# A change to a kernel

A Trainium2 kernel in raw Bass. Each change is traced through the code before it is run; then its result is given, and at the end why.

## The inputs

From the reference program:

~~~python
D_MODEL = 1024
BATCH = 1
SEQ = 256
DEPTH = 2
D_FF = 2816
NORM_EPS = 1e-6
LRU_WIDTH = 512
LRU_HEADS = 8
LRU_HEAD_DIM = LRU_WIDTH // LRU_HEADS
LRU_CONV_WIDTH = 4
LRU_C = 8.0
MLA_HEADS = 8
QK_NOPE_DIM = 64
QK_ROPE_DIM = 32
V_HEAD_DIM = 64
Q_LORA_RANK = 384
KV_LORA_RANK = 256
ROPE_THETA = 10000.0
Q_BLOCK = 128
CONV_CH = 512
CONV_WIDTH = 31
N_BRANCH = 3
IN_A = 2 * LRU_WIDTH
IN_B = Q_LORA_RANK + KV_LORA_RANK + QK_ROPE_DIM
IN_C = 2 * CONV_CH
IN_G = N_BRANCH * D_MODEL
D_IN = IN_A + IN_B + IN_C + IN_G
MAX_POS_OFFSET = 4096
HEAD_DIM = 64
FOX_HEADS = 4
NSA_HEADS = 8
NSA_KV_GROUPS = 2
DIL_HEADS = 4
MIX_WIDTH = (FOX_HEADS + NSA_HEADS + DIL_HEADS) * HEAD_DIM
DIL_PATTERNS = ((128, 1), (512, 4), (2048, 16))
ROPE_THETA_2 = 500000.0
ROPE_DIM = HEAD_DIM // 4
CMP_BLOCK = 32
CMP_STRIDE = 16
CMP_HIDDEN = 4 * HEAD_DIM
SEL_BLOCK = 64
SEL_TOPK = 16
NSA_WINDOW = 512
CONV_WIDTH_2 = 3
RMS_EPS = 1e-6
NEG_INF = -1e30
FORCE_SCORE = 1e9
N_IN = sum(IN_SPLITS)
def setup_inputs(seed=0):
    out = dict(first_inputs(seed))
    for name, value in second_inputs(seed + 1).items():
        if name != "x":
            out[name + "_2"] = value
    return out
def setup_inputs(seed=0):
    import zlib
    import numpy as np
    out = dict(_drawn_inputs(seed))
    spreads = {}
    factors = {'ffn1_norm': 3.328,
     'lru_b_gate': 32.303,
     'q_norm': 8.0,
     'kv_norm': 5.043,
     'conv_ln_g': 2.842,
     'ffn2_norm': 3.959,
     'b_nsa_gate_2': 8.0,
     'cmp_pos_k_2': 4.987,
     'conv_b_2': 4.937,
     'conv_ln_b': 5.925,
     'conv_b_out': 3.657}
    for name, (base, spread) in spreads.items():
        noise = np.random.default_rng([zlib.crc32(name.encode()), seed]).standard_normal(out[name].shape)
        drawn = base * np.exp(spread * noise) if base else spread * noise
        out[name] = __import__('jax').numpy.asarray(drawn.astype(out[name].dtype))
    for name, factor in factors.items():
        out[name] = (out[name] * factor).astype(out[name].dtype)
    return out
~~~

## The kernel

This version passes the check below. Parts that the changes do not touch are left out, as marked.

~~~python
import concourse.bass as bass
from concourse import mybir
from contextlib import ExitStack
import numpy as np
F32 = mybir.dt.float32
F32R = mybir.dt.float32r
I32 = mybir.dt.int32
ACT = mybir.ActivationFunctionType
ALU = mybir.AluOpType
AX = mybir.AxisListType
T = 256
P = 128
D = 1024
KT = D // P
DEPTH = 2
FF = 2816
FT = FF // P
# ... lines 18 to 21 left out
AHEAD = 3
EPS = 1e-6
# ... lines 24 to 40 left out
QKV_HEADS, NOPE, ROPE, VD = 8, 64, 32, 64
MLA_SCALE = (NOPE + ROPE) ** -0.5
CONV_TAPS, LRU_TAPS = 31, 4
def columns(fields):
    at, out = 0, {}
    for name, n in fields:
        out[name] = at
        at += n
    return out, at
# ... lines 50 to 68 stand in the diff
            s.append(("stat_mu", 0))
        if u == LN_AFTER:
            s.append(("stat_ln", 0))
    return s + [("C", t) for t in range(8)] + [("O", i) for i in range(5)]
# ... lines 73 to 80 stand in the diff
class Groups:
    def __init__(self, steps, freer=FREER, fixed=FIXED_BANK):
        self.mark, self.bank, self.freer = {}, {}, {}
        marks = 0
        self.freed_until, main, last, self.before = {"a": 0, "v": 0}, 0, {}, {}
        for kind, i in steps:
# ... lines 87 to 108 left out
        self.marks, self.last = marks, last
class Signal:
    def __init__(self, sem, per, ahead=0):
        self.sem, self.per, self.ahead = sem, per, ahead
# ... lines 113 to 120 left out
    last = {("lr", 0): ("li", 1), ("uq", 0): ("uq", 1), ("uq", 2): ("uq", 3), ("uk", 0): ("uv", 1)}
# ... lines 122 to 126 left out
FOX_HEADS, NSA_HEADS, DIL_HEADS, HD = 4, 8, 4, 64
GROUPS = 2
ATTN_SCALE = HD ** -0.5
CMP_BLOCK, CMP_STRIDE = 32, 16
N_CMP = (T - CMP_BLOCK) // CMP_STRIDE + 1
SLOT = 16
DIL_PATTERNS = ((128, 1), (512, 4), (2048, 16))
ROPE2_HALF = 8
# ... lines 135 to 179 left out
    out += [mark["up0", j] for j in range(FT)]
    return out + [mark["down0", t] - 1 + half for t in range(KT) for half in range(2)]
# ... lines 182 to 188 stand in the diff
        def sbuf(name, shape, dt=F32, stack=ctx):
            return stack.enter_context(nc.sbuf_tensor(name, shape, dt))
# ... lines 191 to 196 left out
        const = sbuf("const", [P, NCONST])
        vec = sbuf("vec", [P, NVEC])
        scr = sbuf("scr", [P, KT, T])
        sq = sbuf("sq", [P, 2, T])
# ... lines 201 to 206 stand in the diff
        eps_col = const[:, CONST["eps"]:CONST["eps"] + 1]
        tiny_col = const[:, CONST["tiny"]:CONST["tiny"] + 1]
        with ExitStack() as phase:
            hid_hi = sbuf("hid_hi", [P, FT, T], F32R, phase)
            hid_lo = sbuf("hid_lo", [P, FT, T], F32R, phase)
            silu = sbuf("silu", [P, 2, T], F32, phase)
            hid = sbuf("hid", [P, 2, T], F32, phase)
# ... lines 214 to 250 left out
        lat_acc = q1[:, 6:8].rearrange("p a t -> p (a t)")
        ratio = pad_r[:, :, LRU_TAPS - 1:]
# ... lines 253 to 260 stand in the diff
            h1 = sbuf("h1", [P, 4, 2 * SLOT], F32, phase)
            h_rep = sbuf("h_rep", [P, 2, 4, 2 * SLOT], F32, phase)
# ... lines 263 to 281 left out
        banks = [ctx.enter_context(nc.psum_tensor(f"bank{b}", [P, 512], F32)) for b in range(8)]
        def col(name, n=0, at=VEC1, rows=slice(0, P)):
            return vec[rows, at[name] + n:at[name] + n + 1]
        def signal(name, per=0, ahead=0):
            return Signal(ctx.enter_context(nc.semaphore(name)), per, ahead)
# ... lines 287 to 292 left out
        class Work:
# ... lines 294 to 298 left out
            def out(self, group):
                return banks[self.g.bank[group]]
            def done(self, layer, group, more=0):
                return self.done_sem(layer, self.g.mark[group] + more)
            def bank_free(self, layer, group):
                before = self.g.before[group]
                wrapped = before is None
                before = before or self.g.last[self.g.bank[group]]
                who, n = self.g.freer[before]
                s = self.freed[who]
                return s(layer, n - s.per) if wrapped else s(layer, n)
            def wait_banks_free(self, pe, layer, groups, taken=()):
# ... lines 311 to 319 left out
                for who, n in latest.items():
                    pe.wait_ge(*self.freed[who](layer, n))
            def freed_sem(self, group):
                return self.freed[self.g.freer[group][0]].sem
# ... lines 324 to 327 left out
        first = Stream("1", UNITS1, used_marks1(work1.g.mark))
        consts_in = signal("consts_in")
# ... lines 330 to 337 stand in the diff
                self.sq_ready = signal(f"sq_ready_{tag}", norms * KT)
                self.sq_summed = signal(f"sq_summed_{tag}", norms * KT, ahead=1)
# ... lines 340 to 347 left out
        vec_full = signal("vec_full", 16)
        vec_free = signal("vec_free", 2, ahead=1)
# ... lines 350 to 386 left out
        o_hi_ready = signal("o_hi_ready", 4)
# ... lines 388 to 396 stand in the diff
        x_new = signal("x_new", 2 * KT)
        rotated = signal("rotated", 6)
# ... lines 399 to 419 left out
        hid2_made = signal("hid2_made", FT)
        silu2_ready = signal("silu2_ready", FT)
        hid2_hi_ready = signal("hid2_hi_ready", FT)
        hid2_ready = signal("hid2_ready", FT)
        def load_unit(sp, st, l, s, src, more=0):
# ... lines 425 to 427 left out
        def split_hi(act, st, work, l, s, more=0, half=0, floor=0):
            n, before = st.units[s] * P, s - SPLIT_SLOTS
            act.wait_ge(*st.raw_full[s % RAW_SLOTS](l, half * 16 + 16 * (s // RAW_SLOTS + 1)))
            if before >= 0 or floor:
                act.wait_ge(*work.done_sem(l, more + max(st.used[before] if before >= 0 else 0, floor)))
            else:
                act.wait_ge(*work.done_sem(l, st.used[before] - work.g.marks))
            act.activation(w_hi[:, s % SPLIT_SLOTS, 0:n], raw[:, s % RAW_SLOTS, 0:n], ACT.Copy).then_inc(st.hi_ready.sem, 1)
        def split_lo(dve, st, l, s, more=0):
            n = st.units[s] * P
            dve.wait_ge(*st.hi_ready(l, more + (s + 1)))
            dve.tensor_tensor(w_lo[:, s % SPLIT_SLOTS, 0:n], raw[:, s % RAW_SLOTS, 0:n],
                              w_hi[:, s % SPLIT_SLOTS, 0:n].bitcast(F32), ALU.subtract).then_inc(st.lo_ready.sem, 1)
        class Splitter:
            def __init__(self, one, units):
                self.one, self.next, self.units = one, 0, units
            def until(self, s):
                while self.next <= min(s, self.units - 1):
                    self.one(self.next)
                    self.next += 1
# ... lines 448 to 453 left out
        def first_products(pe, nm, l, m, outs):
            for k in range(KT):
                pe.wait_ge(*nm.h_hi_ready(l, KT * m + k + 1))
# ... lines 457 to 460 left out
            for k in range(KT):
                pe.wait_ge(*nm.h_ready(l, KT * m + k + 1))
# ... lines 463 to 471 left out
        def norm_pe(pe, work, nm, l, n):
            pe.wait_ge(*nm.sq_summed(l, KT * n + KT))
            pe.wait_ge(*work.bank_free(l, ("stat", n)))
            out = work.out(("stat", n))[:, 0:T]
# ... lines 476 to 481 stand in the diff
            act.activation(std[:], work.out(("stat", n))[:, 0:T], ACT.Ln, scale=1.0 / D, bias=eps_col)
            act.drain().then_inc(work.freed_sem(("stat", n)), 1)
            act.activation(std[:], std[:], ACT.Exp, scale=-0.5).then_inc(nm.std_ready.sem, 1)
        def norm_act_split(act, nm, l, m):
            for t in range(KT):
                act.wait_ge(*nm.normed(l, KT * m + t + 1))
                act.activation(h_hi[:, t], scr[:, t], ACT.Copy).then_inc(nm.h_hi_ready.sem, 1)
        def norm_dve(dve, nm, l, n, m, gains):
            dve.wait_ge(*nm.std_ready(l, n + 1))
            for t in range(KT):
                dve.scalar_tensor_tensor(scr[:, t], x[:, t], gains(t), std[:], ALU.mult, ALU.mult).then_inc(nm.normed.sem, 1)
            for t in range(KT):
                dve.wait_ge(*nm.h_hi_ready(l, KT * m + t + 1))
                dve.tensor_tensor(h_lo[:, t], scr[:, t], h_hi[:, t].bitcast(F32), ALU.subtract).then_inc(nm.h_ready.sem, 1)
        def square(act, nm, l, k, src, parity):
            act.wait_ge(*nm.sq_summed(l, k - 2))
            act.activation(sq[:, parity], src, ACT.Square).then_inc(nm.sq_ready.sem, 1)
        def sum_squares(pool, nm, l, first_k):
            pool.drain()
            pool.wait_ge(*nm.sq_ready(l, first_k + 1))
            pool.tensor_tensor(acc[:], sq[:, 0], sq[:, 1], ALU.add).then_inc(nm.sq_summed.sem, 2)
            for t in range(2, KT - 1):
                pool.drain()
                pool.wait_ge(*nm.sq_ready(l, first_k + t))
                pool.tensor_tensor(acc[:], acc[:], sq[:, t % 2], ALU.add).then_inc(nm.sq_summed.sem, 2 if t == KT - 2 else 1)
# ... lines 507 to 543 left out
        def ffn_act(act, l, w, at, n, split):
            up, down, st, work = f"up{w}", f"down{w}", first, work1
            def gated(j, more, parity, split_next):
                bank = banks[j % 4]
                act.wait_ge(*work.done(l, (up, 0), more + j))
                act.activation(silu[:, parity], bank[:, 0:T], ACT.Silu).then_inc(silu_ready.sem, 1)
                split_next()
                act.wait_ge(*work.taken(l, (up, 0), more + j))
                act.activation(hid_hi[:, more + j], hid[:, parity], ACT.Copy).then_inc(hid_hi_ready.sem, 1)
            floor = work.g.mark[up, 0] - 1
# ... lines 554 to 573 left out
        def ffn_dve(dve, l, w, at, n, split):
            up, down, st, work = f"up{w}", f"down{w}", first, work1
            def gated(j, more, parity, split_next):
                bank = banks[j % 4]
                dve.wait_ge(*silu_ready(l, more + (w * FT + j + 1)))
                dve.tensor_tensor(hid[:, parity], silu[:, parity], bank[:, T:2 * T], ALU.mult).then_inc(work.freed["v"].sem, 1)
                split_next()
                dve.wait_ge(*hid_hi_ready(l, more + (w * FT + j + 1)))
                dve.tensor_tensor(hid_lo[:, more + j], hid[:, parity], hid_hi[:, more + j].bitcast(F32),
                                  ALU.subtract).then_inc(hid_ready.sem, 1)
# ... lines 584 to 619 left out
        def values_pe(pe, out, v, probs_t, parity, start=True):
# ... lines 621 to 638 left out
        def softmax_dve_sums(dve, row, parity, ready, signal_, gates=None):
            dve.wait_ge(*ready)
            inv = row[:, 8 * parity + 4:8 * parity + 6]
# ... lines 642 to 646 left out
        def softmax_act_norm(act, probs, row, parity, ready, signal_):
            act.wait_ge(*ready)
            act.activation(probs[:, parity, 0:P], probs[:, parity, 0:P], ACT.Identity,
                           scale=row[:, 8 * parity + 4:8 * parity + 5])
            act.activation(probs[:, parity, P:384], probs[:, parity, P:384], ACT.Identity,
                           scale=row[:, 8 * parity + 5:8 * parity + 6]).then_inc(signal_.sem, 1)
# ... lines 653 to 753 left out
        def mixer1_act(act, l, split):
            st, work = first, work1
            for kind, i in EVAC1:
# ... lines 757 to 765 left out
                if kind == "pb":
                    act.wait_ge(*work.done(l, g))
                    for half in range(2):
                        t, src = 2 * i + half, out[:, half * T:half * T + T]
# ... lines 770 to 858 left out
                elif kind == "stat_ln":
# ... lines 860 to 869 left out
                    act.activation(cv_hi[:], conv[:], ACT.Copy).then_inc(cv_hi_ready.sem, 1)
# ... lines 871 to 877 left out
        def log1p_series(dve, e, out, s, s2):
# ... lines 879 to 887 left out
            for n in (13, 11, 9, 7, 5, 3, 1):
# ... lines 889 to 891 left out
                dve.tensor_scalar(out, out, 1.0 / n, None, ALU.add)
            dve.drain()
            dve.tensor_tensor(out, out, s, ALU.mult)
# ... lines 895 to 907 stand in the diff
                        else:
                            last = dve.scalar_tensor_tensor(conv[:, t], glu[:, t, j:j + T], w, conv[:, t], ALU.mult, ALU.add)
                        if j == CONV_TAPS - 1 and t == 3:
# ... lines 911 to 915 left out
            def convolve(n):
                for _ in range(n):
                    next(tap, None)
            for kind, i in EVAC1:
# ... lines 920 to 951 left out
                elif g == ("li", 1):
                    dve.wait_ge(*decay_ready(l, 1))
                    dve.tensor_tensor(r_g[:], ratio, r_g[:], ALU.subtract).then_inc(ratio_ready.sem, 1)
# ... lines 955 to 964 left out
                elif kind == "stat_lat":
# ... lines 966 to 972 left out
                    dve.tensor_tensor(lat_lo[:], lat[:], lat_hi[:].bitcast(F32), ALU.subtract).then_inc(lat_split.sem, 1)
                    dve.wait_ge(*ya_hi_ready(l, 1))
                    dve.tensor_tensor(ya_lo[:], xa[:], ya_hi[:].bitcast(F32), ALU.subtract).then_inc(ya_split.sem, 1)
                elif kind == "pc":
                    dve.wait_ge(*sig_ready(l, i + 1))
                    dve.scalar_tensor_tensor(glu[:, i, CONV_TAPS - 1:], out[:, 0:T], col("b_pc", i), gate[:, i % 2],
                                             ALU.add, ALU.mult).then_inc(work.freed_sem(g), 1)
# ... lines 980 to 985 stand in the diff
                    dve.wait_ge(*q_nope_ready(l, i + 1))
# ... lines 987 to 992 left out
                    dve.tensor_tensor(q1[64:96, 2 * i:2 * i + 2], a, b, ALU.add).then_inc(q_ready.sem, 1)
# ... lines 994 to 1002 left out
                elif kind == "V":
                    dve.wait_ge(*o_hi_ready(l, i + 1))
                    dve.tensor_tensor(o1_lo[:, i], out[:, 0:T], o1_hi[:, i].bitcast(F32), ALU.subtract).then_inc(work.freed_sem(g), 1)
# ... lines 1006 to 1053 left out
        def c2(name, n=0, rows=slice(0, P), width=1):
            return const2[rows, CONST2[name] + n:CONST2[name] + n + width]
        def v2(name, n=0, rows=slice(0, P), width=1):
            return vec[rows, bass.ds(n + VEC2[name], width)]
# ... lines 1058 to 1173 left out
        def mixer2_act(act, l, split):
            st, work = second, work2
            for kind, i in STEPS2:
# ... lines 1177 to 1204 left out
                elif kind == "vb":
                    act.activation(v2b[:, i], out[:, 0:VB_COLS], ACT.Copy).then_inc(work.freed_sem(g), 1)
# ... lines 1207 to 1211 left out
                elif kind == "c2":
                    act.activation(v_cmp[:], out[:, P:P + HD], ACT.Copy)
                    act.activation(k_cmp[0:64, 0:SLOT], out[0:64, 0:SLOT], ACT.Copy)
                    act.activation(k_cmp[64:P, SLOT:2 * SLOT], out[64:P, 0:SLOT], ACT.Copy).then_inc(work.freed_sem(g), 1)
                    act.wait_ge(*forget_abs(l, 1))
                    act.activation(decay[:, 2], decay[:, 1], ACT.Exp, scale=-1.0).then_inc(forget_exp.sem, 1)
# ... lines 1218 to 1220 left out
                elif kind == "TC":
                    act.activation(p_cmp_t[:], out[:, 0:T], ACT.Copy).then_inc(work.freed_sem(g), 1)
# ... lines 1223 to 1225 left out
                elif kind == "T":
                    if i >= 2:
                        act.wait_ge(*work.done(l, ("W" if i - 2 in LAST_OF_TILE else "V", i - 2)))
                    act.activation(probs_t2[:, i % 2, :], out[:, 0:384], ACT.Copy).then_inc(work.freed_sem(g), 1)
                elif kind == "W":
                    act.activation(o2_hi[:, tile_of(i)], out[:, 0:T], ACT.Copy).then_inc(o2_hi_ready.sem, 1)
                elif kind == "O":
# ... lines 1233 to 1239 stand in the diff
            dve.memset(k_cmp[:], 0.0)
            dve.memset(win[:], 0.0).then_inc(win_cleared.sem, 1)
            for kind, i in STEPS2:
# ... lines 1243 to 1246 left out
                if kind == "R":
# ... lines 1248 to 1254 left out
                    dve.tensor_tensor(rot, out[:, 0:width].rearrange("p (a t) -> p a t", t=T), wide(sin2), ALU.mult).then_inc(work.freed_sem(g), 1)
                    dve.tensor_tensor(part, part, wide(cos2), ALU.mult)
                    dve.drain()
                    dve.tensor_tensor(part, part, rot, ALU.add).then_inc(rotated.sem, 1)
                    if i == 1:
# ... lines 1260 to 1265 left out
                        dve.tensor_tensor(win_lo[:], win[:], win_hi[:].bitcast(F32), ALU.subtract).then_inc(win_split.sem, 1)
# ... lines 1267 to 1291 left out
                elif kind == "SC":
# ... lines 1293 to 1295 left out
                    src = out[:, 0:2 * NSA_HEADS * SLOT].rearrange("p (h n) -> p h n", n=SLOT)
# ... lines 1297 to 1306 left out
                        dve.tensor_tensor(per_q(p_cmp, q), per_q(p_cmp, q), mask("cmp_keep", q), ALU.mult)
# ... lines 1308 to 1335 left out
                elif kind == "W":
                    n = TILE_DONE.index(i)
# ... lines 1338 to 1382 stand in the diff
                        split_hi(act, st, work, l, base + 2 * g + e, it * 4, it * 2)
                    output(g, it * 2)
            split.next = base + 12
            split.until(base + 2 * 7)
            output(6, 0)
            output(7, 0)
# ... lines 1389 to 1396 stand in the diff
                        part = into[:, parity, back:T]
                        last = dve.scalar_tensor_tensor(part, out[:, half * T:half * T + T - back], wcol(more + j, half, 2 - back),
                                                        part, ALU.mult, ALU.add)
                    if back == 1:
# ... lines 1401 to 1417 stand in the diff
                    split_lo(dve, st, l, base + u, it * 4)
            split.next = base + 12
            split.until(len(st.units) - 1)
        MAGIC = 1.5 * 2 ** 23
        def rotary_dve(dve, table, pos, whole, freq, phase, done):
            dve.tensor_scalar(table, pos, freq, None, ALU.mult)
            dve.drain()
            dve.tensor_scalar(whole, table, phase, 1.0 / TWO_PI, ALU.add, ALU.mult)
            dve.drain()
            dve.tensor_scalar(whole, whole, MAGIC, None, ALU.add)
            dve.drain()
            dve.tensor_scalar(whole, whole, -MAGIC, None, ALU.add)
            for part in (6.28125, 0.0019350051879882812, 3.019915981956753e-07):
                dve.drain()
                dve.scalar_tensor_tensor(table, whole, -part, table, ALU.mult, ALU.add)
            dve.drain()
            dve.tensor_scalar(table, table, phase, 3.1415925, ALU.add, ALU.min)
# ... lines 1435 to 1442 stand in the diff
        def stream(w, units, at, l, count=1):
            start = sum(units[:at]) * BLOCK
            n = units[at] * BLOCK
            view = w[l, start:start + n * count].rearrange("(u p n) -> u p n", p=P, n=units[at] * P)
            return view
# ... lines 1448 to 1456 stand in the diff
                for at in (0, FFN1_AT):
                    if at:
                        for s in range(MIX1_AT, FFN1_AT):
# ... lines 1460 to 1468 stand in the diff
                sp.wait_ge(*vec2_free(l, 0))
                sp.dma_start(vec[:, 0:NVEC2], io["vec2"][l]).then_inc(vec2_full.sem, 16)
                for s in range(FFN2_AT):
                    load_unit(sp, second, l, s, stream(io["w2"], UNITS2, s, l)[0])
# ... lines 1473 to 1484 stand in the diff
                norm_pe(pe, work1, n1, l, 1)
                mixer1_pe(pe, l)
                norm_pe(pe, work1, n1, l, 2)
# ... lines 1488 to 1513 stand in the diff
                ffn_act(act, l, 0, 0, 0, split)
                norm_act_root(act, work1, n1, l, 1)
# ... lines 1516 to 1547 stand in the diff
                return lambda s: split_lo(dve, first, l, s)
# ... lines 1549 to 1594 stand in the diff
            with pool.Fori(0, DEPTH) as l:
                sum_squares(pool, n1, l, KT + 1)
# ... lines 1597 to 1605 stand in the diff
    return w.reshape(k // P, P, c).transpose(1, 0, 2).reshape(P, -1)
def unit(*parts):
    return np.concatenate(parts, axis=1).ravel()
# ... lines 1609 to 1620 left out
def mixer1_units(i, l):
    w = i["w_in"][l]
    pa, pb, pc, pg = np.split(w, [1024, 1696, 2720], axis=1)
    key = np.concatenate([np.zeros((D, 64), w.dtype), pe_swapped(pb[:, 640:672])], axis=1)
    lat = np.concatenate([pb[:, 0:640], key], axis=1)
    uq = i["w_uq"][l].reshape(384, QKV_HEADS, NOPE + ROPE)
    uq = np.concatenate([uq[..., :NOPE], pe_swapped(uq[..., NOPE:])], axis=-1)
    ukv = i["w_ukv"][l].reshape(256, QKV_HEADS, NOPE + VD)
    uk = np.ascontiguousarray(ukv[..., :NOPE]).reshape(256, -1)
    uv = np.ascontiguousarray(ukv[..., NOPE:]).reshape(256, -1)
# ... lines 1631 to 1639 left out
    for kind, n in UNIT_ORDER1:
# ... lines 1641 to 1652 left out
        elif kind in branches:
# ... lines 1654 to 1661 left out
    return np.stack([np.concatenate(units) for units in layers])
# ... lines 1663 to 1680 left out
def causal_bias():
    q, k = np.arange(P)[:, None], np.arange(P)[None, :]
    tri = np.where(k <= q, 0.0, MASKED)
    return np.concatenate([tri, np.zeros((P, P)), tri], axis=1)
def const_of(i):
    freq, phase = np.zeros((P, 1)), np.zeros((P, 1))
# ... lines 1687 to 1694 stand in the diff
def mixer2_units(i, l):
    names = ("fq", "fk", "fv", "ff", "nq", "kc", "vc", "ks", "vs", "kw", "vw", "ng", "dq", "dk", "dv")
# ... lines 1697 to 1707 left out
    for kind, n in UNIT_ORDER2:
        if kind == "f":
            out.append(tiles_of(tiles, F_TILES[n]))
        elif kind in ("va", "vb"):
# ... lines 1712 to 1719 left out
def vec2_of(i, l):
    pos = lambda a: a.reshape(16, 2 * HD).T
    by = dict(norm0=cols(i["attn_pre_norm_2"][l]), norm1=cols(i["attn_post_norm_2"][l]), norm2=cols(i["ffn_pre_norm_2"][l]),
              norm3=cols(i["ffn_post_norm_2"][l]),
# ... lines 1724 to 1730 left out
def const2_of():
# ... lines 1732 to 1744 left out
    n = np.arange(SLOT)
    keep = np.stack([(n[None] < N_CMP) & (n[None] * CMP_STRIDE + CMP_BLOCK - 1 <= (p + P * half)[:, None]) for half in range(2)], axis=1)
# ... lines 1747 to 1758 stand in the diff
    from concourse.bass_utils import run_bass_kernel_spmd as run
    i = {name: np.asarray(a) for name, a in i.items()}
# ... lines 1761 to 1773 left out
    io = {n: nc.dram_tensor("in_" + n, a.shape, mybir.dt.from_np(a.dtype), kind="ExternalInput").ap() for n, a in arrays.items()}
    io["out"] = nc.dram_tensor("out", (P, KT * T), F32, kind="ExternalOutput").ap()
# ... lines 1776 to 1779 left out
~~~

## The check

Each version is built for the chip and then run in the instruction-level simulator with its race detector on. The run must end, and the outputs must be finite and agree with the reference within bounds. A version can fail by a data race, a semaphore race, a deadlock, NaN or inf, wrong values, a read of memory that it has not written, or a refusal by the build. The simulator fills memory that was never written with NaN and refuses most reads of bytes that still belong to an earlier tile.

## Change 1, to the kernel above

~~~diff
--- before.py
+++ after.py
@@ -50,19 +50,22 @@
 VEC1, NVEC1 = columns([("norm0", 8), ("norm1", 8), ("norm2", 8), ("b_pb", 6), ("b_pc", 8), ("b_pa", 8), ("b_gate", 24),
                        ("lru_w", 16), ("lru_b", 4), ("lru_br", 4), ("lru_bi", 4), ("lam", 4), ("q_norm", 3),
                        ("kv_norm", 2), ("dw_w", 4 * CONV_TAPS), ("dw_b", 4), ("ln_g", 4), ("ln_b", 4), ("b_pw", 8)])
-CONST, NCONST = columns([("ones", P), ("ident", P), ("causal", 384), ("freq1", 1), ("phase1", 1), ("eps", 1), ("tiny", 1), ("final", 8)])
+CONST, NCONST = columns([("ones", P), ("ident", P), ("causal", 384), ("freq1", 1), ("phase1", 1), ("eps", 1), ("tiny", 1), ("final", 8),
+                         ("freq_c", 1), ("freq_s", 1), ("phase_c", 1), ("phase_s", 1)])
 def first_steps():
     s = [("pa", i) for i in range(4)] + [("pb", 0), ("pb", 1)]
     s += [("lr", 0), ("lr", 1), ("li", 0), ("li", 1)]
-    s += [("pb", 2), ("pc", 0), ("stat_lat", 0), ("pc", 1), ("pc", 2), ("pc", 3)]
+    s += [("pb", 2), ("pc", 0), ("pc", 1), ("stat_lat", 0), ("pc", 2), ("pc", 3)]
     s += [("uq", i) for i in range(4)] + [("uk", 0), ("uk", 1), ("uv", 0), ("uv", 1)]
     s += [("S", 0), ("S", 1)]
     for u in range(8):
-        s += [("A", u), ("T", u)]
-        if u % 2:
-            s.append(("V", u // 2))
+        s.append(("A", u))
+        if u and u % 2 == 0:
+            s.append(("V", u // 2 - 1))
+        s.append(("T", u))
         if u + 2 < QKV_HEADS:
             s.append(("S", u + 2))
+    s.append(("V", 3))
     for u in range(8):
         s.append(("B", u))
         if u == MU_AFTER:
@@ -73,8 +76,8 @@
 MU_AFTER, LN_AFTER = 4, 6
 STEPS1 = first_steps()
 EVAC1 = list(STEPS1)
-EVAC1.remove(("pc", 0))
-EVAC1.insert(EVAC1.index(("stat_lat", 0)) + 1, ("pc", 0))
+EVAC1.remove(("stat_lat", 0))
+EVAC1.insert(EVAC1.index(("pc", 0)), ("stat_lat", 0))
 FREER = dict(pb="a", pc="v", pa="a", stat_lat="a", uq="v", uk="a", uv="a", lr="a", li="a", S="v", T="a", V="v",
              A="v", C="a", B="v", O="v", stat_mu="v", stat_ln="a", stat="a", up="v", down="v")
 FIXED_BANK = dict(stat_lat=7, stat_mu=7, stat_ln=7, stat=7, T=6, V=7)
@@ -182,7 +185,7 @@
 VEC2, NVEC2 = columns([("norm0", 8), ("norm1", 8), ("norm2", 8), ("norm3", 8), ("b_forget", 1), ("b_nsa", 24),
                        ("pos_k", 16), ("pos_v", 16), ("w2k", 128), ("w2v", 128), ("conv_w", 3 * 2 * FT), ("conv_b", 2 * FT)])
 CONST2, NCONST2 = columns([("perm", P), ("dil", 384), ("pick", FOX_HEADS * P), ("cmp_bias", 2 * SLOT), ("cmp_keep", 2 * SLOT),
-                           ("own", NSA_HEADS), ("freq_c", 1), ("freq_s", 1), ("phase_c", 1), ("phase_s", 1)])
+                           ("own", NSA_HEADS)])
 NVEC = max(NVEC1, NVEC2)
 def build(nc, io):
     with ExitStack() as ctx:
@@ -201,6 +204,8 @@
         acc = sbuf("acc", [P, T])
         std = sbuf("std", [P, T])
         trig1 = sbuf("trig1", [P, T])
+        cos2 = sbuf("cos2", [P, T])
+        sin2 = sbuf("sin2", [P, T])
         ones = const[:, CONST["ones"]:CONST["ones"] + P]
         ident = const[:, CONST["ident"]:CONST["ident"] + P]
         causal = const[:, CONST["causal"]:CONST["causal"] + 384]
@@ -253,8 +258,6 @@
         with ExitStack() as phase:
             sbuf("spacer", [P, 52 * 256], F32, phase)
             const2 = sbuf("const2", [P, NCONST2], F32, phase)
-            cos2 = sbuf("cos2", [P, T], F32, phase)
-            sin2 = sbuf("sin2", [P, T], F32, phase)
             v2a = sbuf("v2a", [P, 2, 512], F32, phase)
             v2b = sbuf("v2b", [P, 2, VB_COLS], F32, phase)
             gates2 = sbuf("gates2", [P, 2, 24], F32, phase)
@@ -330,8 +333,7 @@
         x_in = signal("x_in")
         credited = signal("credited")
         out_done = signal("out_done")
-        setup_v = signal("setup_v")
-        setup_p = signal("setup_p")
+        turned = signal("turned")
         trig_ready = signal("trig_ready")
         class Norms:
             def __init__(self, tag, norms, made):
@@ -388,9 +390,7 @@
         work2 = Work("2", layer_steps2(), FREER2, FIXED_BANK2)
         second = Stream("2", UNITS2, used_marks2(work2.g.mark))
         n2 = Norms("2", 4, 2)
-        x_final = signal("x_final")
         consts2_in = signal("consts2_in")
-        turned = signal("turned")
         trig2_ready = signal("trig2_ready")
         vec2_full = signal("vec2_full", 16)
         vec2_free = signal("vec2_free", 2, ahead=1)
@@ -476,6 +476,14 @@
             pe.matmul(out, ones, acc[:], start=True, stop=False)
             pe.wait_ge(*nm.sq_ready(l, KT * n + KT))
             pe.matmul(out, ones, sq[:, (KT - 1) % 2], start=False, stop=True).then_inc(work.done_sem.sem, 1)
+        def norm_pe_direct(pe, work, nm, l, n):
+            pe.wait_ge(*work.bank_free(l, ("stat", n)))
+            for t in range(KT):
+                pe.wait_ge(*nm.sq_ready(l, KT * n + t + 1))
+                last = pe.matmul(work.out(("stat", n))[:, 0:T], ones, sq[:, t % 2], start=t == 0, stop=t == KT - 1)
+                if t < KT - 1:
+                    last.then_inc(nm.sq_summed.sem, 2 if t == KT - 2 else 1)
+            last.then_inc(work.done_sem.sem, 1)
         def norm_act_root(act, work, nm, l, n):
             act.preload_act_table_set(LOG_EXP)
             act.wait_ge(*work.done(l, ("stat", n)))
@@ -895,13 +903,13 @@
             dve.drain()
             dve.tensor_scalar(out, out, 2.0, None, ALU.mult)
             dve.drain()
-        TAPS_AT = dict(uq=4, uk=5, uv=5, S=2, A=3, B=8)
+        TAPS_AT = dict(pc=7, uq=3, uk=4, uv=4, S=2, A=4, B=9)
         def mixer1_dve(dve, l, split):
             st, work = first, work1
             def taps():
-                for j in range(CONV_TAPS):
+                for pair, j in ((pair, j) for pair in range(2) for j in range(CONV_TAPS)):
                     dve.drain()
-                    for t in range(4):
+                    for t in range(2 * pair, 2 * pair + 2):
                         w = col("dw_w", CONV_TAPS * t + j)
                         if j == 0:
                             last = dve.tensor_scalar(conv[:, t], glu[:, t, 0:T], w, col("dw_b", t), ALU.mult, ALU.add)
@@ -980,6 +988,9 @@
                     if i == 1:
                         dve.tensor_tensor(rope_t[64:96, 0, 0:T], key_pe[64:96], trig1[64:96], ALU.mult)
                         dve.tensor_tensor(rope_t[64:96, 1, 0:T], key_pe[96:128], trig1[96:128], ALU.mult).then_inc(key_terms.sem, 1)
+                        convolve(TAPS_AT[kind])
+                    if i > 1:
+                        convolve(TAPS_AT[kind])
                 elif kind == "uq":
                     if i == 0:
                         dve.wait_ge(*key_rope_ready(l, 1))
@@ -1233,7 +1244,7 @@
                     for half, t in enumerate(O2_UNITS[i]):
                         src = out[:, half * T:half * T + T]
                         square(act, n2, l, KT + t + 1, src, t % 2)
-                        last = act.activation(scr[:, t], src, ACT.Copy)
+                        last = act.activation(scr[:, t], src, ACT.Identity, scale=v2("norm1", t))
                     last.then_inc(work.freed_sem(g), 1)
         def mixer2_dve(dve, l, split):
             st, work = second, work2
@@ -1338,45 +1349,53 @@
                     dve.wait_ge(*o2_hi_ready(l, n + 1))
                     dve.tensor_tensor(o2_lo[:, tile_of(i)], out[:, 0:T], o2_hi[:, tile_of(i)].bitcast(F32),
                                       ALU.subtract).then_inc(work.freed_sem(g), 1)
-        def post_norm_dve(dve, l, n, m, gains):
+        def post_norm_dve(dve, l, n, m):
             dve.wait_ge(*n2.std_ready(l, n + 1))
+            pair = lambda ap, t: ap[:, t:t + 2]
+            for t in range(0, KT + 2, 2):
+                if t < KT:
+                    dve.tensor_tensor(pair(scr, t), pair(scr, t), std[:].unsqueeze(1).to_broadcast([P, 2, T]), ALU.mult)
+                if t:
+                    dve.tensor_tensor(pair(x, t - 2), pair(x, t - 2), pair(scr, t - 2), ALU.add).then_inc(x_new.sem, 2)
+                dve.drain()
+        def squares_of_new(act, l, n):
             for t in range(KT):
-                dve.scalar_tensor_tensor(scr[:, t], scr[:, t], gains(t), std[:], ALU.mult, ALU.mult)
-            dve.drain()
-            for t in range(KT):
-                dve.tensor_tensor(x[:, t], x[:, t], scr[:, t], ALU.add).then_inc(x_new.sem, 1)
-        def post_norm_act(act, l, n, m):
-            norm_act_root(act, work2, n2, l, n)
-            for t in range(KT):
-                act.wait_ge(*x_new(l, KT * m + t + 1))
-                square(act, n2, l, KT * (n + 1) + t + 1, x[:, t], t % 2)
+                act.wait_ge(*x_new(l, n // 2 * KT + t + 1))
+                square(act, n2, l, KT * n + t + 1, x[:, t], t % 2)
         def ffn2_act(act, l, split):
             up, down, st, work, at = "up0", "down0", second, work2, FFN2_AT
             floor = work.g.mark[up, 0] - 1
             wcol = lambda j, half, tap: v2("conv_w", j + tap * 2 * FT + half * FT)
             bcol = lambda j, half: v2("conv_b", j + half * FT)
-            def gated(j, more, parity, split_next):
-                out = banks[j % 4]
+            def high_part(j, more):
+                act.wait_ge(*hid2_made(l, more + (j + 1)))
+                act.activation(hid_hi[:, more + j], hid[:, j % 2], ACT.Copy).then_inc(hid2_hi_ready.sem, 1)
+            def gated(j, more, split_next):
+                out, parity = banks[j % 4], j % 2
                 act.wait_ge(*work.done(l, (up, 0), more + j))
                 act.activation(silu[:, parity], out[:, 0:T], ACT.Identity, scale=wcol(more + j, 0, 2), bias=bcol(more + j, 0))
                 act.activation(conv2[:, parity], out[:, T:2 * T], ACT.Identity, scale=wcol(more + j, 1, 2),
                                bias=bcol(more + j, 1)).then_inc(last_tap_ready.sem, 1)
                 split_next()
+                if j:
+                    high_part(j - 1, more)
                 act.wait_ge(*work.taken(l, (up, 0), more + j))
                 act.activation(silu[:, parity], silu[:, parity], ACT.Silu).then_inc(silu2_ready.sem, 1)
-                act.wait_ge(*hid2_made(l, more + (j + 1)))
-                act.activation(hid_hi[:, more + j], hid[:, parity], ACT.Copy).then_inc(hid2_hi_ready.sem, 1)
+            for j in range(2):
+                gated(j, 0, lambda: split.until(at + j + AHEAD))
             with act.Fori(0, 4) as it:
-                for u in range(4):
-                    gated(u, it * 4, u % 2, lambda: split_hi(act, st, work, l, at + u + AHEAD, it * 4, it * 2, floor))
-            split.next = at + 16 + AHEAD
-            for j in range(16, FT):
-                gated(j, 0, j % 2, lambda: split.until(at + j + AHEAD))
+                for u in range(2, 6):
+                    gated(u, it * 4, lambda: split_hi(act, st, work, l, at + u + AHEAD, it * 4, it * 2, floor))
+            split.next = at + 18 + AHEAD
+            for j in range(18, FT):
+                gated(j, 0, lambda: split.until(at + j + AHEAD))
+            high_part(FT - 1, 0)
             base = at + FT + AHEAD
             def output(t, more):
                 act.wait_ge(*work.done(l, (down, 0), more * 2 + 2 * t))
                 square(act, n2, l, more + (KT * 3 + t + 1), banks[2 + t % 2][:, 0:T], t % 2)
-                act.activation(scr[:, more + t], banks[2 + t % 2][:, 0:T], ACT.Copy).then_inc(work.freed["a"].sem, 1)
+                act.activation(scr[:, more + t], banks[2 + t % 2][:, 0:T], ACT.Identity,
+                               scale=v2("norm3", more + t)).then_inc(work.freed["a"].sem, 1)
             with act.Fori(0, 3) as it:
                 for g in range(2):
                     for e in range(2):
@@ -1389,8 +1408,12 @@
         def ffn2_dve(dve, l, split):
             up, st, work, at = "up0", second, work2, FFN2_AT
             wcol = lambda j, half, tap: v2("conv_w", j + tap * 2 * FT + half * FT)
-            def gated(j, more, parity, split_next):
-                out = banks[j % 4]
+            def low_part(j, more):
+                dve.wait_ge(*hid2_hi_ready(l, more + (j + 1)))
+                dve.tensor_tensor(hid_lo[:, more + j], hid[:, j % 2], hid_hi[:, more + j].bitcast(F32),
+                                  ALU.subtract).then_inc(hid2_ready.sem, 1)
+            def gated(j, more, split_next):
+                out, parity = banks[j % 4], j % 2
                 dve.wait_ge(*last_tap_ready(l, more + (j + 1)))
                 for back in (1, 2):
                     for half, into in enumerate((silu, conv2)):
@@ -1401,17 +1424,19 @@
                         dve.drain()
                 last.then_inc(work.freed["v"].sem, 1)
                 split_next()
+                if j:
+                    low_part(j - 1, more)
                 dve.wait_ge(*silu2_ready(l, more + (j + 1)))
                 dve.tensor_tensor(hid[:, parity], silu[:, parity], conv2[:, parity], ALU.mult).then_inc(hid2_made.sem, 1)
-                dve.wait_ge(*hid2_hi_ready(l, more + (j + 1)))
-                dve.tensor_tensor(hid_lo[:, more + j], hid[:, parity], hid_hi[:, more + j].bitcast(F32),
-                                  ALU.subtract).then_inc(hid2_ready.sem, 1)
+            for j in range(2):
+                gated(j, 0, lambda: split.until(at + j + AHEAD))
             with dve.Fori(0, 4) as it:
-                for u in range(4):
-                    gated(u, it * 4, u % 2, lambda: split_lo(dve, st, l, at + u + AHEAD, it * 4))
-            split.next = at + 16 + AHEAD
-            for j in range(16, FT):
-                gated(j, 0, j % 2, lambda: split.until(at + j + AHEAD))
+                for u in range(2, 6):
+                    gated(u, it * 4, lambda: split_lo(dve, st, l, at + u + AHEAD, it * 4))
+            split.next = at + 18 + AHEAD
+            for j in range(18, FT):
+                gated(j, 0, lambda: split.until(at + j + AHEAD))
+            low_part(FT - 1, 0)
             base = at + FT + AHEAD
             with dve.Fori(0, 3) as it:
                 for u in range(4):
@@ -1435,8 +1460,8 @@
             dve.drain()
             dve.tensor_scalar(table, table, -3.1415925, None, ALU.max).then_inc(done.sem, 1)
         pos_i = scr[:, 0].bitcast(I32)
-        freq1 = const[:, CONST["freq1"]:CONST["freq1"] + 1]
-        phase1 = const[:, CONST["phase1"]:CONST["phase1"] + 1]
+        pos2_i = scr[:, 3].bitcast(I32)
+        c1 = lambda name: const[:, CONST[name]:CONST[name] + 1]
         final_gain = lambda t: const[:, CONST["final"] + t:CONST["final"] + t + 1]
         xv = lambda ap: ap.rearrange("p (k t) -> p k t", k=KT)
         w1_rows = io["w1"].shape[1]
@@ -1448,9 +1473,10 @@
         block = ctx.enter_context(nc.Block())
         @block.sync
         def _(sp):
+            sp.dma_start(x[:], xv(io["x"])).then_inc(x_in.sem, 16)
             sp.dma_start(const[:], io["const"]).then_inc(consts_in.sem, 16)
-            sp.dma_start(x[:], xv(io["x"])).then_inc(x_in.sem, 16)
-            sp.dma_start(pos_i, io["pos1"].to_broadcast([P, T])).then_inc(x_in.sem, 16)
+            sp.dma_start(pos_i, io["pos1"].to_broadcast([P, T])).then_inc(consts_in.sem, 16)
+            sp.dma_start(pos2_i, io["pos2"].to_broadcast([P, T])).then_inc(consts_in.sem, 16)
             with sp.Fori(0, DEPTH) as l:
                 sp.wait_ge(*vec_free(l, 0))
                 sp.dma_start(vec[:, 0:NVEC1], io["vec1"][l]).then_inc(vec_full.sem, 16)
@@ -1460,9 +1486,8 @@
                             load_unit(sp, first, l, s, stream(io["w1"], UNITS1, s, l)[0])
                     load_loop(sp, first, l, stream(io["w1"], UNITS1, at, l, FT), at, FT, 16)
                     load_loop(sp, first, l, stream(io["w1"], UNITS1, at + FT, l, 2 * KT), at + FT, 2 * KT, HALF)
-            sp.wait_ge(*x_final(0, KT))
+            sp.wait_ge(*x_new(0, KT))
             sp.dma_start(const2[:], io["const2"]).then_inc(consts2_in.sem, 16)
-            sp.dma_start(pos_i, io["pos2"].to_broadcast([P, T])).then_inc(consts2_in.sem, 16)
             sp.wait_ge(*vec_free(DEPTH, 0))
             sp.wait_ge(*first.lo_ready(DEPTH - 1, len(UNITS1)))
             with sp.Fori(0, DEPTH) as l:
@@ -1473,12 +1498,12 @@
                 load_loop(sp, second, l, stream(io["w2"], UNITS2, FFN2_AT, l, FT), FFN2_AT, FT, 16)
                 load_loop(sp, second, l, stream(io["w2"], UNITS2, FFN2_AT + FT, l, 2 * KT), FFN2_AT + FT, 2 * KT, HALF)
             for t in range(0, KT, 2):
-                sp.wait_ge(*x_new(DEPTH - 1, KT + t + 2))
+                sp.wait_ge(*x_new(DEPTH, t + 2))
                 sp.dma_start(xv(io["out"])[:, t:t + 2], x[:, t:t + 2]).then_inc(out_done.sem, 16)
             sp.wait_ge(out_done.sem, 16 * KT // 2)
         @block.tensor
         def _(pe):
-            pe.wait_ge(consts_in.sem, 16)
+            pe.wait_ge(consts_in.sem, 48)
             with pe.Fori(0, DEPTH) as l:
                 norm_pe(pe, work1, n1, l, 0)
                 ffn_pe(pe, first, work1, n1, l, 0, 0, 0, hid_ready)
@@ -1488,26 +1513,27 @@
                 ffn_pe(pe, first, work1, n1, l, 1, FFN1_AT, 2, hid_ready)
             norm_pe(pe, work1, n1, DEPTH, 0)
             with pe.Fori(0, DEPTH) as l:
-                norm_pe(pe, work2, n2, l, 0)
+                norm_pe_direct(pe, work2, n2, l, 0)
                 mixer2_pe(pe, l)
                 norm_pe(pe, work2, n2, l, 1)
-                norm_pe(pe, work2, n2, l, 2)
+                norm_pe_direct(pe, work2, n2, l, 2)
                 ffn_pe(pe, second, work2, n2, l, 0, FFN2_AT, 1, hid2_ready)
                 norm_pe(pe, work2, n2, l, 3)
         @block.scalar
         def _(act):
             def one(l):
                 return lambda s: split_hi(act, first, work1, l, s)
-            act.wait_ge(setup_v.sem, 1)
-            act.activation(trig1[:], trig1[:], ACT.Sin).then_inc(trig_ready.sem, 1)
-            act.wait_ge(x_in.sem, 32)
+            act.wait_ge(x_in.sem, 16)
             for t in range(KT):
                 square(act, n1, 0, t + 1, x[:, t], t % 2)
+            act.wait_ge(consts_in.sem, 48)
+            act.wait_ge(*turned(0, 1))
+            act.activation(trig1[:], trig1[:], ACT.Sin).then_inc(trig_ready.sem, 1)
             with act.Fori(0, DEPTH) as l:
-                act.wait_ge(*vec_full(l, 16))
                 split = Splitter(one(l), len(UNITS1))
                 split.until(0)
                 norm_act_root(act, work1, n1, l, 0)
+                act.wait_ge(*vec_full(l, 16))
                 norm_act_split(act, n1, l, 0)
                 split.until(AHEAD - 1)
                 act.preload_act_table_set(SILU)
@@ -1516,32 +1542,31 @@
                 norm_act_split(act, n1, l, 1)
                 mixer1_act(act, l, split)
                 norm_act_root(act, work1, n1, l, 2)
+                act.drain().then_inc(vec_free.sem, 1)
                 norm_act_split(act, n1, l, 2)
                 act.preload_act_table_set(SILU)
                 ffn_act(act, l, 1, FFN1_AT, 2, split)
-                act.drain().then_inc(vec_free.sem, 1)
             norm_act_root(act, work1, n1, DEPTH, 0)
-            for t in range(KT):
-                act.wait_ge(*x_final(0, t + 1))
-                square(act, n2, 0, t + 1, x[:, t], t % 2)
-            act.wait_ge(*turned(0, 2))
+            act.wait_ge(*turned(0, 3))
             act.activation(cos2[:], cos2[:], ACT.Sin)
             act.activation(sin2[:], sin2[:], ACT.Sin).then_inc(trig2_ready.sem, 1)
             with act.Fori(0, DEPTH) as l:
-                act.wait_ge(*vec2_full(l, 16))
                 split = Splitter(lambda s: split_hi(act, second, work2, l, s), len(UNITS2))
+                squares_of_new(act, l, 0)
                 split.until(0)
                 norm_act_root(act, work2, n2, l, 0)
+                act.wait_ge(*vec2_full(l, 16))
                 norm_act_split(act, n2, l, 0)
                 split.until(AHEAD - 1)
                 mixer2_act(act, l, split)
-                post_norm_act(act, l, 1, 0)
+                norm_act_root(act, work2, n2, l, 1)
+                squares_of_new(act, l, 2)
                 norm_act_root(act, work2, n2, l, 2)
                 norm_act_split(act, n2, l, 1)
                 act.preload_act_table_set(SILU)
                 ffn2_act(act, l, split)
-                post_norm_act(act, l, 3, 1)
                 act.drain().then_inc(vec2_free.sem, 1)
+                norm_act_root(act, work2, n2, l, 3)
         @block.vector
         def _(dve):
             def one(l):
@@ -1549,46 +1574,44 @@
             for s in (first.lo_ready, work1.done_sem, work1.freed["v"], work1.freed["a"], n1.sq_summed, vec_free,
                       second.lo_ready, work2.done_sem, work2.freed["v"], work2.freed["a"], n2.sq_summed, vec2_free):
                 dve.sem_inc(s.sem, s.per)
-            dve.wait_ge(consts_in.sem, 16)
-            dve.wait_ge(x_in.sem, 32)
+            dve.wait_ge(consts_in.sem, 48)
             dve.tensor_copy(scr[:, 1], pos_i)
+            dve.tensor_copy(scr[:, 4], pos2_i)
             dve.drain()
-            rotary_dve(dve, trig1[:], scr[:, 1], scr[:, 2], freq1, phase1, setup_v)
+            rotary_dve(dve, trig1[:], scr[:, 1], scr[:, 2], c1("freq1"), c1("phase1"), turned)
+            rotary_dve(dve, cos2[:], scr[:, 4], scr[:, 5], c1("freq_c"), c1("phase_c"), turned)
+            rotary_dve(dve, sin2[:], scr[:, 4], scr[:, 6], c1("freq_s"), c1("phase_s"), turned)
+            dve.wait_ge(*trig_ready(0, 1))
+            dve.wait_ge(x_in.sem, 16)
             with dve.Fori(0, DEPTH) as l:
-                dve.wait_ge(*vec_full(l, 16))
                 split = Splitter(one(l), len(UNITS1))
                 split.until(0)
+                dve.wait_ge(*vec_full(l, 16))
                 norm_dve(dve, n1, l, 0, 0, lambda t: col("norm0", t))
                 split.until(AHEAD - 1)
                 ffn_dve(dve, l, 0, 0, 0, split)
                 norm_dve(dve, n1, l, 1, 1, lambda t: col("norm1", t))
                 mixer1_dve(dve, l, split)
                 norm_dve(dve, n1, l, 2, 2, lambda t: col("norm2", t))
+                dve.drain().then_inc(vec_free.sem, 1)
                 ffn_dve(dve, l, 1, FFN1_AT, 2, split)
-                dve.drain().then_inc(vec_free.sem, 1)
             dve.wait_ge(*n1.std_ready(DEPTH, 1))
             for t in range(KT):
-                dve.scalar_tensor_tensor(x[:, t], x[:, t], final_gain(t), std[:], ALU.mult, ALU.mult).then_inc(x_final.sem, 1)
-            dve.wait_ge(consts2_in.sem, 32)
-            dve.drain()
-            dve.tensor_copy(scr[:, 1], pos_i)
-            dve.drain()
-            rotary_dve(dve, cos2[:], scr[:, 1], scr[:, 2], c2("freq_c"), c2("phase_c"), turned)
-            dve.drain()
-            rotary_dve(dve, sin2[:], scr[:, 1], scr[:, 2], c2("freq_s"), c2("phase_s"), turned)
+                dve.scalar_tensor_tensor(x[:, t], x[:, t], final_gain(t), std[:], ALU.mult, ALU.mult).then_inc(x_new.sem, 1)
             dve.wait_ge(*trig2_ready(0, 1))
+            dve.wait_ge(consts2_in.sem, 16)
             with dve.Fori(0, DEPTH) as l:
-                dve.wait_ge(*vec2_full(l, 16))
                 split = Splitter(lambda s: split_lo(dve, second, l, s), len(UNITS2))
                 split.until(0)
+                dve.wait_ge(*vec2_full(l, 16))
                 norm_dve(dve, n2, l, 0, 0, lambda t: v2("norm0", t))
                 split.until(AHEAD - 1)
                 mixer2_dve(dve, l, split)
-                post_norm_dve(dve, l, 1, 0, lambda t: v2("norm1", t))
+                post_norm_dve(dve, l, 1, 0)
                 norm_dve(dve, n2, l, 2, 1, lambda t: v2("norm2", t))
                 ffn2_dve(dve, l, split)
-                post_norm_dve(dve, l, 3, 1, lambda t: v2("norm3", t))
                 dve.drain().then_inc(vec2_free.sem, 1)
+                post_norm_dve(dve, l, 3, 1)
         @block.gpsimd
         def _(pool):
             sum_squares(pool, n1, 0, 1)
@@ -1597,9 +1620,8 @@
                 mixer1_pool(pool, l)
                 sum_squares(pool, n1, l, 2 * KT + 1)
                 sum_squares(pool, n1, l, 3 * KT + 1)
-            sum_squares(pool, n2, 0, 1)
             with pool.Fori(0, DEPTH) as l:
-                for n in range(1, 5):
+                for n in (1, 3):
                     sum_squares(pool, n2, l, KT * n + 1)
 def tile_blocks(w, rows=None):
     k, c = w.shape
@@ -1687,8 +1709,13 @@
     inv = 10000.0 ** (-np.arange(0, ROPE, 2, dtype=np.float64) / ROPE)
     freq[64:128, 0] = np.concatenate([inv, inv, -inv, inv])
     phase[64:96] = np.pi / 2
+    inv2 = 500000.0 ** (-2.0 * np.arange(ROPE2_HALF) / (2 * ROPE2_HALF))
+    d = np.arange(P) % HD
+    freq2 = np.where(d < 2 * ROPE2_HALF, inv2[d % ROPE2_HALF], 0.0)
     parts = dict(ones=np.ones((P, P)), ident=np.eye(P), causal=causal_bias(), freq1=freq, phase1=phase,
-                 eps=np.full((P, 1), EPS), tiny=np.full((P, 1), 1e-30))
+                 eps=np.full((P, 1), EPS), tiny=np.full((P, 1), 1e-30),
+                 freq_c=freq2[:, None], freq_s=np.where(d < ROPE2_HALF, -freq2, freq2)[:, None],
+                 phase_c=np.full((P, 1), np.pi / 2), phase_s=np.zeros((P, 1)))
     parts = {k: v.astype(np.float32) for k, v in parts.items()}
     parts["final"] = cols(i["final_norm"])
     return np.concatenate([parts[k] for k in CONST], axis=1)
@@ -1747,12 +1774,8 @@
     own = np.zeros((P, NSA_HEADS))
     for head in range(NSA_HEADS):
         own[SLOT * head:SLOT * head + SLOT, head] = 1
-    inv = 500000.0 ** (-2.0 * np.arange(ROPE2_HALF) / (2 * ROPE2_HALF))
-    d = p % HD
-    freq = np.where(d < 2 * ROPE2_HALF, inv[d % ROPE2_HALF], 0.0)
     parts = dict(perm=perm, dil=dil, pick=pick.reshape(P, -1), cmp_bias=np.where(keep, 0.0, MASKED).reshape(P, -1),
-                 cmp_keep=keep.reshape(P, -1), own=own, freq_c=freq[:, None], freq_s=np.where(d < ROPE2_HALF, -freq, freq)[:, None],
-                 phase_c=np.full((P, 1), np.pi / 2), phase_s=np.zeros((P, 1)))
+                 cmp_keep=keep.reshape(P, -1), own=own)
     return np.concatenate([parts[name].astype(np.float32) for name in CONST2], axis=1)
 def kernel(**i):
     import concourse.bacc as bacc
~~~

### Trace

1. Hunks in order.
- `CONST` gains four rotary columns; `CONST2` loses them; the host code moves with them.
- `first_steps`: `stat_lat` moves after `("pc",1)`; each `V` moves before the next `T`; `EVAC1` evacuates `stat_lat` before `("pc",0)`.
- `cos2`, `sin2` become permanent SBUF tensors, 1 KiB per partition each.
- `setup_v`, `setup_p`, `x_final` go; `turned` serves three tables.
- New `norm_pe_direct`: eight matmuls on `sq`, incrementing `sq_summed`.
- `taps()` runs tiles 0,1 then 2,3; new `TAPS_AT`; `convolve` in `pc`.
- The post-norm gains move into ScalarE Identity copies; `post_norm_dve` works on pairs; `squares_of_new`.
- `ffn2_act`/`ffn2_dve`: hi and lo parts delayed by one `j`, loop over j=2..17.
- Sync: loads regrouped on `x_in` (16) and `consts_in` (48); `x_new` shifted by 8.
- `vec_full`, `vec_free`, `vec2_full`, `vec2_free` points move; GpSimd sums only norms 1 and 3.

2. Start-up waits. `consts_in` gets three DMAs, and PE, ACT and DVE wait for 48. `x_in` gets one; ACT and DVE wait for 16. `turned` rises 1, 2, 3 on DVE; ACT waits for 1 and 3. `consts2_in` gets one DMA, wait 16. All are full counts.

3. Consecutive `rotary_dve` calls lose the drain between them. Call 1 uses `trig1`, `scr[:,1]`, `scr[:,2]`; call 2 `cos2`, `scr[:,4]`, `scr[:,5]`; call 3 `sin2`, `scr[:,4]` (read only), `scr[:,6]`. No written bytes are shared. Both copies are followed by `dve.drain()`.

4. Is `norm_dve`'s write of `scr[:,4..6]` ordered after calls 2 and 3? `trig_ready` covers only call 1. Each call has `dve.drain()` after its last access to `whole` and `pos`; only the final two instructions on `table` follow. That drain closes it. ACT's Sin on `cos2`/`sin2` follows `turned(0,3)`. The removed `setup_p` has no use in the printed lines.

5. `x_new` (16 per layer). The final gain adds 8. Layer 0: `squares_of_new(l,0)` waits 1..8; `post_norm_dve` n=1 adds 4×2, reaching 16; `squares_of_new(l,2)` waits 9..16; n=3 reaches 24. Layer 1 waits 17..24, then 25..32; the end is 40. The output waits `x_new(DEPTH,t+2)` = 34, 36, 38, 40. Odd thresholds from 9 on are met only by the pair's increment of 2; the same pattern of 2 exists in `sum_squares`, and one instruction meets each wait. `x_new(0,KT)` = 8 equals the old `x_final` wait.

6. `post_norm_dve` trips. t=0: scale pair 0, drain. t=2: scale pair 2, add pair 0, drain. t=8: add pair 6, drain. Each add reads a pair scaled one drain earlier. `scr` was written by ACT before `norm_act_root`'s drain and `std_ready`. The broadcast `std` has a zero step in a later dim, partitions from dim 0, same start quadrant. The product src·gain·std is unchanged in value.

7. `norm_pe_direct` counts. Increments for t=0..5 are 1 each, t=6 is 2: total 8, as in `sum_squares` (2+4+2). `square` k waits `sq_summed(k-2)`: k=3 overwrites `sq[:,0]` after matmul 0; k=8 overwrites `sq[:,1]` after matmul 5, count 6. The next norm's k=1 waits count 7, met by t=6. Its k=2 waits count 8, also met by t=6, and overwrites `sq[:,1]`, read by matmul 7. Those squares come after `norm_act_root(n)` on ACT, which waited `work.done(("stat",n))`, raised by matmul 7. Closed. Per layer the totals stay 4×8 for `sq_ready` and `sq_summed`; the old extra norm (pool n=4) is now layer 1's n=0.

8. GpSimd `acc`. Norm 3's first add overwrites `acc`, read by PE in norm 1; it waits `sq_ready(l,26)`, issued by ACT after `done(("stat",1))`. Bank 7 for the direct norm: `bank_free` precedes its first matmul.

9. `vec_free` raised after norm 2. `ffn_act` and the printed `ffn_dve` lines read no `col(...)`; DVE's drain follows the `norm2` gain reads. The next DMA into `vec` waits both increments. `vec2_free`: ACT's follows `ffn2_act` (last `norm3` read), DVE's follows `ffn2_dve`; `post_norm_dve` no longer reads `vec`. The later `vec_full` waits precede the first gain read on both engines. Sync reaches the `vec` DMA of layer 1 after layer 0's weight loads, which do not depend on it.

10. `ffn2` handshake, j=0: ACT tap, silu; DVE taps, product into `hid[:,0]`. j=1: ACT tap(1), `high_part(0)` waits `hid2_made` 1; DVE taps(1), `low_part(0)` waits `hid2_hi_ready` 1; no cycle. j=2: ACT overwrites `silu[:,0]`, `conv2[:,0]`, read by product 0, known through `high_part(0)`. DVE's product 2 overwrites `hid[:,0]`: ACT's read is closed by `low_part(0)`'s wait. DVE's own read in `low_part(0)` precedes the `back == 1` drain of j=2. Loop: u=2..5, `more`=0..12 gives j=2..17; `j%4` and `j%2` hold since `more` is a multiple of 4; `high_part(u-1, more)` covers 1..16, the tail 17..20, then 21. Splits `at+3`, `at+4` static, `at+5`..`at+20` looped, next `at+21`. `raw_full` count `it*2+s//RAW_SLOTS+1` stays linear; `st.used[before]` for up-units is `mark["up0",j]`, linear in j as far as printed.

11. `v2("norm3", more+t)` uses `bass.ds` with a register, as `wcol` does; fp32 [P,1] scale in SBUF, legal.

12. Taps. 62 rounds of (`pair`, `j`) with two tiles each, so 124 steps. Supply: pc 3×7=21, uq 12, uk 8, uv 8, S 16, A 32, B 27 over its first three tiles, 124 in all, if every kind calls `convolve`; the callers other than `pc` are left out. Pair 0 needs `glu[:,0]`, `glu[:,1]`, written at pc 0 and 1; first tap at i=1 begins with `dve.drain()`. Pair 1 begins at step 63, after pc 3 (21 steps). The end signal at `j==30 and t==3` fires once. Each round drains first, closing the `conv[:,t]` chain.

13. Do the earlier `conv` writes land on bytes still live? The aliases of `conv` are in left-out lines. By pc 1 the `li` work and `lat_split`/`ya_split` are issued on DVE, but `uq` matmuls are later; if `conv` aliased anything read by `uq`, a race would follow. Not shown.

14. `stat_lat` order. PE issues pc 0, pc 1 before `stat_lat`, while ACT and DVE evacuate `stat_lat` first. PE's pc 0 and pc 1 need banks freed by earlier groups (`lr`, `li`), not by pc evacuations, and splits issued earlier. Both groups have freers: `stat_lat` on "a", pc on "v", so the per-engine free counts keep their order; ACT's `uk` frees come later. How splits are paced inside the evacuation loops is left out.

15. `V` shift. `probs_t[:, parity]` of T(u+2) must follow V reading T(u). V0 now precedes T2 on PE, and the marks are computed by `Groups`; the mixer-1 wait itself is left out. Freer "v" order for A, V, S follows `STEPS1` and `EVAC1` alike. T2 cannot complete before V0, matmuls finishing in order per the Trainium skill's TensorE page.

16. Space. Permanent space grows 2 KiB plus 16 bytes, in the first phase too; the total cannot be formed. Phase-2 offsets after `spacer` shift with the common base.

17. Weighing. No printed line yields a fault. The residual risks rank: aliasing of `conv` (step 13), split pacing deadlock (step 14), SBUF room (step 16). The riskiest printed access is ACT's overwrite of `sq[:,1]` after the direct norm, closed by `act.wait_ge(*work.done(l, ("stat", n)))`. The forecast is a pass.

Verdict before the run: it passes the check (chance of passing: 66 in 100).

### Result

The version passed the check.

## Why change 1 passed

A near version deadlocked:

~~~text
DeadlockException: Deadlock detected!
simulate(): machine quiescent with 6 timeline(s) still parked — deadlock:
  The program has branches, so an instruction said to be still to come may never run.
  Core 0: ACT is stuck at I-9340 (Activation, kernel.py:507): sq_summed_2 (Sem170) is 96 and must be >= 97. Everything found on this core that adds to it has run; DVE I-9380 (EventSemaphore, just before kernel.py:1581) is the last in program order.
  Core 0: PL is stuck at I-12289 (EventSemaphore): barrier_Pool_Activation_PE_DVE_SP_gather (Sem96) is 3 and must be >= 4. ACT I-12280 (Drain) would add 1, but comes 14 instructions after I-9340, where ACT is stuck.
[cut]
~~~

From that version to this one (the hunks that bear on the fault; 5 others are left out):

~~~diff
--- before.py
+++ after.py
@@ -1360,9 +1359,8 @@
                     dve.tensor_tensor(pair(x, t - 2), pair(x, t - 2), pair(scr, t - 2), ALU.add).then_inc(x_new.sem, 2)
                 dve.drain()
-        def post_norm_act(act, l, n, m):
-            norm_act_root(act, work2, n2, l, n)
+        def squares_of_new(act, l, n):
             for t in range(KT):
-                act.wait_ge(*x_new(l, KT * m + t + 1))
-                square(act, n2, l, KT * (n + 1) + t + 1, x[:, t], t % 2)
+                act.wait_ge(*x_new(l, n // 2 * KT + t + 1))
+                square(act, n2, l, KT * n + t + 1, x[:, t], t % 2)
         def ffn2_act(act, l, split):
             up, down, st, work, at = "up0", "down0", second, work2, FFN2_AT
@@ -1550,7 +1548,4 @@
                 ffn_act(act, l, 1, FFN1_AT, 2, split)
             norm_act_root(act, work1, n1, DEPTH, 0)
-            for t in range(KT):
-                act.wait_ge(*x_final(0, t + 1))
-                square(act, n2, 0, t + 1, x[:, t], t % 2)
             act.wait_ge(*turned(0, 3))
             act.activation(cos2[:], cos2[:], ACT.Sin)
@@ -1558,4 +1553,5 @@
             with act.Fori(0, DEPTH) as l:
                 split = Splitter(lambda s: split_hi(act, second, work2, l, s), len(UNITS2))
+                squares_of_new(act, l, 0)
                 split.until(0)
                 norm_act_root(act, work2, n2, l, 0)
@@ -1570,5 +1567,5 @@
                 ffn2_act(act, l, split)
                 act.drain().then_inc(vec2_free.sem, 1)
-                post_norm_act(act, l, 3, 1)
+                norm_act_root(act, work2, n2, l, 3)
         @block.vector
         def _(dve):
~~~

The tightest balance is `sq_summed_2`: every `square` waits `nm.sq_summed(l, k - 2)`, so each batch of eight squares needs a summer. This rule comes from the code. The change cuts GpSimd to `for n in (1, 3)` and gives norms 0 and 2 to `norm_pe_direct` inside the layer loop. That gives 32 increments a layer on a credit of 32 (`dve.sem_inc(s.sem, s.per)`), so the count ends at 32 + 2×32 = 96.

The near version ended each layer with `post_norm_act(act, l, 3, 1)`, which squares k = 33..40 for the next layer's norm 0. After layer 1 no such norm runs. With `ahead=1` the base for l=1 is likely 64 (the `Signal` call is left out). Then k=33 and k=34 wait 95 and 96 and pass, while k=35 waits 97. This matches the message: "is 96 and must be >= 97", with every increment already run.

The kernel before the change issued the same trailing squares, and `for n in range(1, 5)` on GpSimd summed them.

The passing version moves those squares to the loop head as `squares_of_new(act, l, 0)` and ends the layer on `norm_act_root(act, work2, n2, l, 3)`. The highest wait in `square` is then k=32, at 64 + 30 = 94, and the last wait in `norm_pe`, `nm.sq_summed(l, KT * n + KT)` for n=3, is 64 + 32 = 96; the final count of 96 meets both. On the chip: not run.

The trace in hindsight. Step 16 is false in part: only `const2` shifts with the common base. It shrinks by 16 bytes and `cos2` and `sin2` (2 KiB) leave the phase, which nearly cancels the growth of the base for `v2a` and the tensors after it. Step 1 is loose on `("V", 3)`, which follows the loop and has no next `T`. Step 7 decided it with 4×8 per layer for `sq_ready` and `sq_summed`. It mapped the old GpSimd n=4 only to layer 1's n=0 and did not say that the last layer's trailing batch is dropped, which is where the near version hung. Step 17 named the `sq[:,1]` overwrite as riskiest instead. Steps 12, 13, 15 and 16 rested on left-out lines, and step 14's claim about which groups free the pc banks was a guess about `Groups`. The run settles, for the simulator only, the `conv` aliasing and the split pacing; the build settles the SBUF room.

To carry over. When the consumer of a counted handshake moves into a layer loop or loses a trip, total the increments over the whole run including the initial credit. Compare that total with the highest wait of the last layer, especially for work issued ahead for a next layer that does not exist.
